# Two-layer transformer trunk with gated linear, differential and strided-group attention

A Trainium2 kernel in Tile, and a series of changes to it. Each change is traced through the code, then its result is given.

The kernel runs an even layer (differential attention and gated linear attention), an odd layer (three attention groups) and a convolutional gated FFN after each. Weights stream through three-slot `raw`, `hi` and `lo` tiles and are split into two F32R parts, and each output block of a large weight product is three matmul passes accumulated in one of eight PSUM banks. The Tensor engine executes in program order, while the Python heap `events`, driven by the estimated clock `now[0]`, interleaves attention steps between GEMM steps and so fixes that order. The other engines may be reordered within their data dependencies, which are tracked per tile. Short-lived tiles of the first layer share the nine slots of tag `t2`, each taken at the tile's first write and freed after its last access.

## The inputs

The reference program's inputs, by name, type and shape:

~~~text
x: float32 [1, 512, 1024]
norm_mix: float32 [2, 1024]
norm_ffn: float32 [2, 1024]
ev_w_in: float32 [1, 1024, 3088]
ev_w_a2: float32 [1, 16, 256]
ev_b_a: float32 [1, 256]
ev_gla_gain: float32 [1, 128]
ev_dq_gain: float32 [1, 64]
ev_dk_gain: float32 [1, 64]
ev_lq1: float32 [1, 64]
ev_lk1: float32 [1, 64]
ev_lq2: float32 [1, 64]
ev_lk2: float32 [1, 64]
ev_diff_gain: float32 [1, 128]
ev_w_out: float32 [1, 1024, 1024]
od_w_in: float32 [1, 1024, 4608]
od_q_gain: float32 [1, 128]
od_k_gain: float32 [1, 128]
od_w_out: float32 [1, 512, 1024]
ffn_w_up: float32 [2, 1024, 5632]
ffn_conv_w: float32 [2, 3, 1, 5632]
ffn_conv_b: float32 [2, 5632]
ffn_w_down: float32 [2, 2816, 1024]
~~~

## The kernel

This version passes the check below.

~~~python
import heapq
from contextlib import ExitStack
import numpy as np
import concourse.bass as bass
import concourse.tile as tile
from concourse import mybir
from concourse._compat import with_exitstack
F32 = mybir.dt.float32
F32R = mybir.dt.float32r
I32 = mybir.dt.int32
AF = mybir.ActivationFunctionType
ALU = mybir.AluOpType
AX = mybir.AxisListType
PSUM = bass.MemoryType.PSUM
P = 128
S = 512
D = 1024
DC = D // P
NT = S // P
DFF = 2816
NF = DFF // P
EPS = 1e-6
NEG = -1e30
C_ID, C_LT, C_SM = 0, P, 2 * P
C_KEEP = C_SM + 8
C_E0, C_E1, C_B, C_SU, C_W0, C_W1, C_W2, C_MC, C_MB, C_MC2, C_MD = (C_KEEP + i * P for i in range(11))
C_N = C_MD + P
def constants():
    i = np.arange(P)
    col, row = i[None, :], i[:, None]
    same = (row // 64) == (col // 64)
    c = np.zeros((P, C_N), np.float32)
    c[:, C_ID:C_ID + P] = np.eye(P)
    c[:, C_E0:C_E0 + P] = np.where((col < 64) & (row <= col), -1 / 16, 0)
    c[:, C_E1:C_E1 + P] = np.where(col < 64, np.where((row > col) & (row < 64), 1 / 16, 0),
                                   np.where((row >= 64) & (row <= col), -1 / 16, 0))
    c[:, C_B:C_B + P] = np.where(same & (row <= col), 1 / 16, 0)
    c[:, C_SU:C_SU + P] = np.where(row > col, 1 / 16, 0)
    c[:, C_MC:C_MC + P] = c[:, C_MC2:C_MC2 + P] = np.where(col > row, NEG, 0)
    c[:, C_MB:C_MB + P] = np.where(col < row, NEG, 0)
    c[:, C_MD:C_MD + P] = np.where((row % 4 == col % 4) & (col <= row), 0, NEG)
    c[:, C_LT:C_LT + P] = np.where(row <= col, 1, 0)
    c[:, C_SM + 0] = 1 / 16
    c[:, C_SM + 1] = np.where(i < 64, 1 / 16, 0)
    c[:, C_SM + 2] = np.where(i < 64, 1, 0)
    c[:, C_SM + 3] = np.where(i < 64, 0.125, 0)
    c[:, C_SM + 4] = np.where(i < 64, 0, 0.125)
    c[:, C_SM + 5] = 1.0
    c[:, C_SM + 6] = EPS
    return c
@with_exitstack
def trunk_kernel(ctx: ExitStack, tc: tile.TileContext, x, norm_mix, norm_ffn, ev_w_in, ev_w_a2, ev_b_a,
                 ev_gla_gain, ev_dq_gain, ev_dk_gain, ev_lq1, ev_lk1, ev_lq2, ev_lk2, ev_diff_gain, ev_w_out,
                 od_w_in, od_q_gain, od_k_gain, od_w_out, ffn_w_up, ffn_conv_w, ffn_conv_b, ffn_w_down,
                 consts, out):
    nc = tc.nc
    V, A, G, T = nc.vector, nc.scalar, nc.gpsimd, nc.tensor
    per = ctx.enter_context(tc.tile_pool(name="per", bufs=1))
    wp = ctx.enter_context(tc.tile_pool(name="wp", bufs=2))
    sm = ctx.enter_context(tc.tile_pool(name="sm", bufs=4))
    tmp = ctx.enter_context(tc.tile_pool(name="tmp", bufs=2))
    ps = ctx.enter_context(tc.tile_pool(name="ps", bufs=8, space=PSUM))
    dr = ctx.enter_context(tc.tile_pool(name="dr", bufs=1, space=bass.MemoryType.DRAM))
    ctx.enter_context(tc.manual_schedule(engines={T.engine}))
    def bank():
        return ps.tile([P, 512], F32, name="bank")
    LN_EXP = "natural_log_exp_and_others"
    A.preload_act_table_set(LN_EXP)
    cst = per.tile([P, C_KEEP], F32, name="cst")
    A.dma_start(cst[:, C_ID:C_ID + P], consts[:, C_ID:C_ID + P])
    ident = cst[:, C_ID:C_ID + P]
    ones = cst[:, C_SM + 5:C_SM + 6]
    def con(c0, n=P):
        return cst[:, c0:c0 + n]
    SLAB = 1088
    slabs = []
    def add(src, a, b):
        slabs.append((src, a, b))
    def rows(w, r0, nk, c0, n):
        return w[r0:r0 + nk * P, c0:c0 + n].rearrange("(k p) n -> p k n", p=P)
    loaded = []
    def load_next():
        src, a, b = slabs[len(loaded)]
        n = a * b
        raw = wp.tile([P, SLAB], F32, name="raw", bufs=3)
        hi = wp.tile([P, SLAB], F32R, name="hi", bufs=3)
        lo = wp.tile([P, SLAB], F32R, name="lo", bufs=3)
        nc.sync.dma_start(raw[:, :n].rearrange("p (a b) -> p a b", a=a), src)
        for c0 in range(0, n, SLAB):
            c1 = min(n, c0 + SLAB)
            A.activation(hi[:, c0:c1], raw[:, c0:c1], AF.Copy)
            V.tensor_tensor(out=lo[:, c0:c1], in0=raw[:, c0:c1], in1=hi.bitcast(F32)[:, c0:c1], op=ALU.subtract)
        v = [t[:, :n].rearrange("p (a b) -> p a b", a=a) for t in (hi, lo)]
        loaded.append(v)
    used = [0]
    def slab():
        i = used[0]
        used[0] += 1
        while len(loaded) < min(i + 3, len(slabs)):
            load_next()
        return loaded[i]
    w0, w1 = ev_w_in[0], od_w_in[0]
    def add_tok(w, c0, n):
        for k0 in range(0, DC, 2):
            add(rows(w, k0 * P, 2, c0, n), 2, n) if n == 512 else None
        if n != 512:
            for k0 in (0, 4):
                add(rows(w, k0 * P, 4, c0, n), 4, n)
    for c0, n in ((2576, 512), (1552, 512), (2064, 512), (0, 512), (1280, 272), (512, 512), (1024, 256)):
        add_tok(w0, c0, n)
    for r0 in (512, 0):
        for c0 in range(0, D, 256):
            add(rows(ev_w_out[0], r0, 4, c0, 256), 4, 256)
    LEAD = 2
    GROUPS = ((0, 8), (8, 8), (16, 6))
    def add_ffn(i):
        for gi, (f0, n) in enumerate(GROUPS):
            for j in range(f0 + (gi > 0), f0 + n + (gi < 2)):
                for half in (0, DFF):
                    add(rows(ffn_w_up[i], 0, 8, half + j * P, P), 8, P)
            for c in range(DC):
                add(rows(ffn_w_down[i], f0 * P, n, c * P, P), n, P)
    add_ffn(0)
    for g, kind in ((0, 0), (0, 1), (1, 0), (1, 1), (2, 0), (2, 1), (1, 2), (2, 2), (0, 2)):
        add_tok(w1, g * 1536 + kind * 512, 512)
    for c0 in range(0, D, 256):
        add(rows(od_w_out[0], 0, 4, c0, 256), 4, 256)
    add_ffn(1)
    xT = per.tile([P, DC, S], F32, name="xT")
    hhi = per.tile([P, DC, S], F32R, name="hhi")
    hlo = per.tile([P, DC, S], F32R, name="hlo")
    def split(hi, lo, src, gain):
        if gain is None:
            A.activation(hi, src, AF.Copy)
            V.tensor_tensor(out=lo, in0=src, in1=hi.bitcast(F32), op=ALU.subtract)
        else:
            A.activation(hi, src, AF.Copy, scale=gain)
            V.scalar_tensor_tensor(out=lo, in0=src, scalar=gain, in1=hi.bitcast(F32), op0=ALU.mult, op1=ALU.subtract)
    def rsqrt(dst, ss, scale):
        shape = list(dst.shape)
        a = sm.tile(shape, F32, name=f"rs_a{shape[1]}")
        y = sm.tile(shape, F32, name=f"rs_y{shape[1]}")
        u = sm.tile(shape, F32, name=f"rs_u{shape[1]}")
        V.tensor_scalar(a, ss, scale, EPS, ALU.mult, ALU.add)
        A.activation(y, a, AF.Ln)
        A.activation(y, y, AF.Exp, scale=-0.5)
        V.tensor_tensor(out=u, in0=y, in1=y, op=ALU.mult)
        V.scalar_tensor_tensor(out=u, in0=u, scalar=-0.5, in1=a, op0=ALU.mult, op1=ALU.mult)
        V.scalar_tensor_tensor(out=dst, in0=u, scalar=1.5, in1=y, op0=ALU.add, op1=ALU.mult)
    def to_h(c, gain):
        split(hhi[:, c], hlo[:, c], xT[:, c], gain[:, c:c + 1])
    sqacc = [None]
    def sumsq(c, first):
        if first:
            sqacc[0] = per.tile([P, S], F32, name="sqacc", tag="row", bufs=1)
            A.activation(sqacc[0], xT[:, c], AF.Square)
        else:
            sq = tmp.tile([P, S], F32, name="sq")
            A.activation(sq, xT[:, c], AF.Square)
            V.tensor_tensor(out=sqacc[0], in0=sqacc[0], in1=sq, op=ALU.add)
    def rstd_of(cols):
        n = len(cols)
        pb = bank()
        for i, v in enumerate(cols):
            T.matmul(pb[:, i:i + 1], v, ones, start=(i == 0), stop=(i == n - 1))
        r = per.tile([P, n], F32, name=f"rstd{n}", bufs=2)
        rsqrt(r, pb[:, :n], 1.0 / D)
        return r
    def rstd_rows(r):
        pb = bank()
        for t in range(NT):
            T.matmul(pb[:, t * P:(t + 1) * P], r[:, t:t + 1].to_broadcast([P, P]), ident, start=(t == 0), stop=(t == NT - 1))
        bc = per.tile([P, S], F32, name="rstd_bc", tag="row", bufs=1)
        A.activation(bc, pb, AF.Copy)
        return bc
    prm = per.tile([P, 40], F32, name="prm")
    gmix = [prm[:, 8 * i:8 * i + 8] for i in range(2)]
    gffn = [prm[:, 16 + 8 * i:24 + 8 * i] for i in range(2)]
    g_gla = prm[:, 32:33]
    g_diff = prm[:, 33:34]
    g_odd = prm[:, 34:35]
    g_dqk = prm[:, 36:37]
    conv = [per.tile([P, 4, 2 * NF], F32, name=f"conv{i}") for i in range(2)]
    lam = per.tile([P, 1], F32, name="lam")
    def masked(out, sc, mask, nm):
        V.tensor_tensor_reduce(out=out, in0=sc, in1=mask, scale=-1.0, scalar=3e38, op0=ALU.add, op1=ALU.min,
                               accum_out=nm)
    rstd = per.tile([P, NT], F32, name="rstd4", bufs=2)
    now = [0.0]
    events = []
    count = [0]
    def at(delay, fn, tag):
        count[0] += 1
        heapq.heappush(events, (now[0] + delay, count[0], tag, fn))
    def fire():
        while events and events[0][0] <= now[0]:
            heapq.heappop(events)[3]()
    def pe(us):
        now[0] += us
    def run(steps):
        for us in steps:
            pe(us)
            fire()
    def drain(tag):
        while any(e[2] == tag for e in events):
            e = heapq.heappop(events)
            now[0] = max(now[0], e[0])
            e[3]()
    PASS = 0.216 / 512
    def tok_gemm(n, lhs, evict, before=None):
        ps = [bank() for _ in range(NT)]
        nsl = 4 if n == 512 else 2
        kper = DC // nsl
        for s in range(nsl):
            whi, wlo = slab()
            if before is not None:
                before(s)
            for t in range(NT):
                for k in range(kper):
                    kc = s * kper + k
                    for j, (a, b) in enumerate(((hhi, whi), (hhi, wlo), (hlo, whi))):
                        T.matmul(ps[t][:, :n], lhs(a[:, kc], t), b[:, k, :n],
                                 start=(kc == 0 and j == 0), stop=(kc == DC - 1 and j == 2))
                if s == nsl - 1:
                    evict(t, ps[t])
                yield 3 * kper * n * PASS
    def nat(v, t):
        return v[:, t * P:(t + 1) * P]
    def feat_gemm(nk, ncol, rhi, rlo, evict):
        whi, wlo = slab()
        for d in range(ncol // P):
            ps = bank()
            for k in range(nk):
                for j, (w, r) in enumerate(((whi, rhi), (wlo, rhi), (whi, rlo))):
                    T.matmul(ps, w[:, k, d * P:(d + 1) * P], r(k), start=(k == 0 and j == 0),
                             stop=(k == nk - 1 and j == 2))
            evict(d, ps)
            yield 3 * nk * 512 * PASS
    def add_x(d, ps):
        V.tensor_tensor(out=xT[:, d], in0=xT[:, d], in1=ps, op=ALU.add)
    def heads(v, n=4):
        return v.rearrange("p (h d) -> p h d", h=n)
    def norm_scale(src, nh, r=None):
        sq = tmp.tile([P, S], F32, name="sq")
        if r is None:
            V.tensor_tensor(out=sq, in0=src, in1=src, op=ALU.mult)
        else:
            A.activation(sq, src, AF.Square, scale=r)
        ss = sm.tile([P, nh], F32, name=f"ss{nh}")
        V.tensor_reduce(out=ss, in_=heads(sq, nh), axis=AX.X, op=ALU.add)
        rr = sm.tile([P, nh], F32, name=f"rr{nh}")
        rsqrt(rr, ss, nh / 512)
        if r is not None:
            V.tensor_scalar(rr, rr, r, None, ALU.mult)
        return rr
    def transposes(src):
        pt = bank()
        for h in range(4):
            T.transpose(pt[:, h * P:(h + 1) * P], src[:, h * P:(h + 1) * P], ident)
        pe(0.43)
        return heads(pt)
    def qk_evict(dst, gain, nh, r, tag, then=None):
        def f(t, ps):
            rr = norm_scale(ps, nh, r(t))
            qn = tmp.tile([P, S], F32, name="qn", bufs=3)
            V.tensor_tensor(out=heads(qn, nh), in0=heads(ps, nh),
                            in1=rr.unsqueeze(2).to_broadcast([P, nh, 512 // nh]), op=ALU.mult)
            def tr():
                pt = transposes(qn)
                if gain is None:
                    A.activation(dst[:, :, t * P:(t + 1) * P], pt, AF.Copy)
                else:
                    A.activation(dst[:, :, t * P:(t + 1) * P], pt, AF.Copy, scale=gain)
                if then is not None:
                    then(t)
            at(6.5 + t, tr, tag)
        return f
    def scaled(dst, r, c0=0, n=512, then=None):
        def f(t, ps):
            A.activation(dst[:, t, c0:c0 + n], ps[:, :n], AF.Copy, scale=r(t))
            if then is not None:
                then(t)
        return f
    def r0(t):
        return rstd[:, t:t + 1]
    with tc.tile_pool(name="m0", bufs=1) as m0, tc.tile_pool(name="t0", bufs=2) as t0:
        def t8(name, dt=F32):
            return m0.tile([P, 4, 512], dt, name=name, tag="t8", bufs=8)
        def t2(shape, name):
            return t0.tile(shape, F32, name=name, tag="t2", bufs=9)
        xh = [t8(f"xh{i}") for i in range(2)]
        xv = x[0].rearrange("(t p) d -> p t d", p=P)
        rowsa = t2([16, P], "rowsa")
        A.dma_start(rowsa, norm_mix.rearrange("l (c p) -> (l c) p", p=P))
        for i in range(4):
            nc.sync.dma_start(xh[i // 2][:, :, i % 2 * 256:i % 2 * 256 + 256], xv[:, :, i * 256:(i + 1) * 256])
            if i < 3:
                load_next()
        rb, lqk, tr4 = t2([P, P], "rb"), t2([P, 4, 64], "lqk"), t2([P, 4, P], "tr4")
        wide = m0.tile([P, 4 * P], F32, name="wide")
        tri = m0.tile([P, 4, P], F32R, name="tri")
        ct = [t2([2 * NF, 4, P], f"ct{i}") for i in range(2)]
        V.memset(rb, 0.0)
        def load_params():
            L = nc.sync
            L.dma_start(cst[:, P:], consts[:, P:C_KEEP])
            L.dma_start(tr4, consts[:, C_E0:C_W0].rearrange("p (a b) -> p a b", a=4))
            L.dma_start(rb[0:16], norm_ffn.rearrange("l (c p) -> (l c) p", p=P))
            for i, a in enumerate((ev_gla_gain, ev_diff_gain, od_q_gain, od_k_gain)):
                L.dma_start(rb[16 + i:17 + i], a)
            for m in range(2):
                L.dma_start(rb[20:21, 64 * m:64 * m + 64], ev_dq_gain)
                L.dma_start(rb[21:22, 64 * m:64 * m + 64], ev_dk_gain)
            L.dma_start(wide, consts[:, C_W0:C_MC + P])
            for i, a in enumerate((ev_lq1, ev_lk1, ev_lq2, ev_lk2)):
                L.dma_start(lqk[:, i], a.to_broadcast([P, 64]))
            for i in range(2):
                L.dma_start(ct[i][:, 0:3], ffn_conv_w[i, :, 0].rearrange("q (c p) -> c q p", p=P))
                L.dma_start(ct[i][:, 3], ffn_conv_b[i].rearrange("(c p) -> c p", p=P))
        def prepare_params():
            pp = bank()
            T.transpose(pp[:, :P], rb, ident)
            pe(0.1)
            V.tensor_copy(prm[:, 16:38], pp[:, :22])
            V.tensor_scalar(prm[:, 34:35], prm[:, 34:35], prm[:, 35:36], float(P) ** -0.5, ALU.mult, ALU.mult)
            V.tensor_scalar(prm[:, 36:37], prm[:, 36:37], prm[:, 37:38], 0.125, ALU.mult, ALU.mult)
            V.tensor_scalar(prm[:, 33:34], prm[:, 33:34], 1.0 - (0.8 - 0.6), None, ALU.mult)
            V.tensor_copy(tri, tr4)
            lp = t2([P, 2, 64], "lp")
            le = t2([P, 2], "le")
            lv = lqk.rearrange("p (m q) d -> p m q d", q=2)
            V.tensor_tensor(out=lp, in0=lv[:, :, 0], in1=lv[:, :, 1], op=ALU.mult)
            V.tensor_reduce(out=le, in_=lp, axis=AX.X, op=ALU.add)
            A.activation(le, le, AF.Exp)
            V.tensor_scalar(lam, le[:, 0:1], le[:, 1:2], 0.8 - 0.6, ALU.subtract, ALU.add)
            for i in range(2):
                pc = bank()
                for q in range(4):
                    T.transpose(pc[:, q * 2 * NF:(q + 1) * 2 * NF], ct[i][:, q], ident[:2 * NF, :2 * NF])
                pe(0.3)
                V.tensor_copy(conv[i].rearrange("p q c -> p (q c)"), pc[:, :8 * NF])
        def first_rstd():
            ss = t2([P, NT, 2], "ss")
            for i in range(2):
                for t in range(NT):
                    junk = tmp.tile([P, S], F32, name="sq")
                    A.activation(junk, xh[i][:, t], AF.Square, accum_out=ss[:, t, i:i + 1])
            sst = t2([P, NT], "sst")
            V.tensor_reduce(out=sst, in_=ss, axis=AX.X, op=ALU.add)
            rsqrt(rstd, sst, 1.0 / D)
        def x_chunks(pair):
            for c in (2 * pair, 2 * pair + 1):
                px = bank()
                for t in range(NT):
                    T.transpose(px[:, t * P:(t + 1) * P], xh[c // 4][:, t, c % 4 * P:c % 4 * P + P], ident)
                pe(0.43)
                split(hhi[:, c], hlo[:, c], px, gmix[0][:, c:c + 1])
                if c % 2:
                    A.activation(xT[:, c], px, AF.Copy)
                else:
                    V.tensor_copy(xT[:, c], px)
        pp = bank()
        T.transpose(pp[:, :16], rowsa, ident[:16, :16])
        V.tensor_copy(prm[:, :16], pp[:, :16])
        x_chunks(0)
        def before(s):
            if s < 3:
                x_chunks(s + 1)
            if s == 2:
                first_rstd()
                load_params()
                at(12.0, prepare_params, "params")
        bv, qT, kT, aqk, ag, ohi, olo, av = (t8("bv"), t8("qT"), t8("kT"), t8("aqk"), t8("ag"), t8("ohi", F32R),
                                             t8("olo", F32R), t8("av"))
        wa2 = m0.tile([32, 256], F32, name="wa2")
        V.memset(wa2, 0.0)
        G.dma_start(wa2[0:16], ev_w_a2[0])
        G.dma_start(wa2[16:17], ev_b_a)
        ar = m0.tile([P, NT, 32], F32, name="ar")
        V.memset(ar, 0.0)
        V.memset(ar[:, :, 16:17], 1.0)
        def head_norm(src, n, dst_hi, dst_lo, gain, gate, tag):
            rr = norm_scale(src, 4)
            if gate is not None:
                V.tensor_tensor(out=src, in0=src, in1=gate, op=ALU.mult)
            on = tmp.tile([P, S], F32, name="qn", bufs=3)
            V.tensor_tensor(out=heads(on), in0=heads(src), in1=rr.unsqueeze(2).to_broadcast([P, 4, P]), op=ALU.mult)
            def tr():
                split(dst_hi[:, :, n * P:(n + 1) * P], dst_lo[:, :, n * P:(n + 1) * P], transposes(on), gain)
            at(7.5, tr, tag)
        FILL = 1.2
        def diff_scores(i):
            n, h = divmod(i, 4)
            nk = (n + 1) * P
            pr, zs = [], []
            for m in range(2):
                sc = bank()
                rs = slice(64 * m, 64 * m + 64)
                T.matmul(sc[:, :nk], qT[rs, h, n * P:(n + 1) * P], kT[rs, h, :nk], start=True, stop=True)
                pe(4 * nk * PASS)
                nm = sm.tile([P, 1], F32, name="nm")
                p = t2([P, 512], f"p{m}")
                masked(p[:, :nk], sc[:, :nk], wide[:, 4 * P - nk:], nm)
                z = sm.tile([P, 1], F32, name=f"z{m}")
                A.activation(p[:, :nk], p[:, :nk], AF.Exp, bias=nm, scale=-1.0, accum_out=z)
                V.reciprocal(z, z)
                pr.append(p)
                zs.append(z)
            V.tensor_scalar(zs[1], zs[1], lam, None, ALU.mult)
            V.tensor_scalar(pr[1][:, :nk], pr[1][:, :nk], zs[1], None, ALU.mult)
            V.scalar_tensor_tensor(out=pr[0][:, :nk], in0=pr[0][:, :nk], scalar=zs[0], in1=pr[1][:, :nk],
                                   op0=ALU.mult, op1=ALU.subtract)
            at(5.5, lambda: diff_tr(n, h, pr[0]), "diff")
            if i < 15:
                at(FILL + 0.55 * (n + 1), lambda: diff_scores(i + 1), "diff")
        def diff_tr(n, h, w):
            nk = (n + 1) * P
            pt = bank()
            for j in range(n + 1):
                T.transpose(pt[:, j * P:(j + 1) * P], w[:, j * P:(j + 1) * P], ident)
            pe(0.107 * (n + 1))
            wT = t2([P, 512], "wT")
            A.activation(wT[:, :nk], pt[:, :nk], AF.Copy)
            at(2.5, lambda: diff_pv(n, h, wT), "diff")
        po = {}
        def diff_pv(n, h, wT):
            if h == 0:
                po[n] = bank()
            for j in range(n + 1):
                T.matmul(po[n][:, h * P:(h + 1) * P], wT[:, j * P:(j + 1) * P], bv[:, j, h * P:(h + 1) * P],
                         start=(h == 0 and j == 0), stop=(h == 3 and j == n))
            pe(0.218 * (n + 1))
            if h == 3:
                o = t0.tile([P, 512], F32, name="o")
                A.activation(o, po[n], AF.Copy)
                head_norm(o, n, ohi, olo, g_diff, None, "diff")
                if n == NT - 1:
                    at(0.5, lambda: gla_sums(0), "gla")
        def after_k(t):
            if t == NT - 1:
                at(1.0, lambda: diff_scores(0), "diff")
        la = m0.tile([P, NT, 2, 256], F32R, name="la")
        dd = m0.tile([P, NT, 8], F32, name="dd")
        St = m0.tile([P, 4, P], F32, name="St")
        Ss = m0.tile([P, 4, P], F32, name="Ss")
        scl = m0.tile([P, 4], F32, name="scl")
        V.memset(scl, 1.0)
        ltm = con(C_LT).bitcast(I32)[:, None, :].to_broadcast([P, 4, P])
        def agr_evict(t, ps):
            A.activation(ar[:, t, 0:16], ps[:, 256:272], AF.Copy, scale=r0(t))
            scaled(ag, r0, 256, 256)(t, ps)
            at(1.0, lambda: decay1(t), "gla")
        def decay1(t):
            pt = bank()
            T.transpose(pt[:32, :P], ar[:, t], ident)
            pe(0.1)
            arT = t0.tile([32, P], F32, name="arT", bufs=1)
            V.tensor_copy(arT, pt[:32, :P])
            at(2.0, lambda: decay2(t, arT), "gla")
        def decay2(t, arT):
            py = bank()
            T.matmul(py[:, :256], arT, wa2, start=True, stop=True)
            pe(0.43)
            ye = t2([P, 2, 256], "ye")
            y, e = ye[:, 0], ye[:, 1]
            A.activation(y, py[:, :256], AF.Copy)
            V.scalar_tensor_tensor(out=e, in0=y, scalar=-1.0, in1=y, op0=ALU.mult, op1=ALU.min)
            A.activation(e, e, AF.Exp)
            A.activation(e, e, AF.Ln, bias=1.0)
            y2 = t2([P, 4, 2, 64], "y2")
            for u in range(2):
                V.scalar_tensor_tensor(out=y2[:, :, u], in0=heads(y), scalar=0.0, in1=heads(e), op0=ALU.min,
                                       op1=ALU.subtract)
            split(heads(la[:, t, 0]), heads(la[:, t, 1]), y2[:, :, 0], None)
            at(4.0, lambda: decay3(t, y2), "gla")
        def decay3(t, y2):
            pd = bank()
            for h in range(4):
                T.matmul(pd[:, 2 * h:2 * h + 2], y2[:, h], con(C_SM, 2), start=(h == 0), stop=(h == 3))
            pe(0.3)
            A.activation(dd[:, t], pd[:, :8], AF.Exp)
        GTICK = 6.0
        def gla_sums(n):
            pe_, pb = bank(), bank()
            for b, q0 in ((pe_, 0), (pb, 2)):
                for u in range(2):
                    for m in range(2):
                        T.matmul(b[:, u * 256:u * 256 + 256], tri[:, q0 + u], la[:, n, m], start=(u == 0 and m == 0),
                                 stop=(u == 1 and m == 1))
            pe(0.87)
            ee = t2([P, 2, 4, 64], "ee")
            eb = t2([P, 2, 4, 64], "eb")
            A.activation(ee.rearrange("p a h d -> p (a h d)"), pe_, AF.Exp)
            A.activation(eb.rearrange("p a h d -> p (a h d)"), pb, AF.Exp)
            q = heads(aqk[:, n, 0:256])
            k = heads(aqk[:, n, 256:512])
            ks = t2([P, 4, 2, 64], "ks")
            qs = t2([P, 4, 2, 64], "qs")
            V.scalar_tensor_tensor(out=ks[:, :, 0], in0=ee[:, 0], scalar=con(C_SM + 2, 1), in1=k, op0=ALU.mult,
                                   op1=ALU.mult)
            V.tensor_tensor(out=ks[:, :, 1], in0=ee[:, 1], in1=k, op=ALU.mult)
            for u in range(2):
                V.scalar_tensor_tensor(out=qs[:, :, u], in0=eb[:, 0], scalar=con(C_SM + 3 + u, 1), in1=q,
                                       op0=ALU.mult, op1=ALU.mult)
            kd = None
            if n < NT - 1:
                kd = t2([P, 4, 2, 64], "kd")
                for u in range(2):
                    V.tensor_tensor(out=kd[:, :, u], in0=eb[:, 1], in1=k, op=ALU.mult)
            at(5.0, lambda: gla_tr(n, ks, qs, kd), "gla")
            if n < NT - 1:
                at(GTICK, lambda: gla_sums(n + 1), "gla")
        def gla_tr(n, ks, qs, kd):
            ksT = t2([P, 4, P], "ksT")
            qsT = t2([P, 4, P], "qsT")
            A.activation(ksT, transposes(ks.rearrange("p h a d -> p (h a d)")), AF.Copy)
            V.tensor_copy(qsT, transposes(qs.rearrange("p h a d -> p (h a d)")))
            at(3.0, lambda: gla_att(n, ksT, qsT, kd), "gla")
        def gla_att(n, ksT, qsT, kd):
            pa = bank()
            for h in range(4):
                T.matmul(pa[:, h * P:(h + 1) * P], ksT[:, h], qsT[:, h], start=(h == 0), stop=(h == 3))
            pe(0.87)
            att = t2([P, 4, P], "att")
            G.memset(att, 0.0)
            V.copy_predicated(out=att, mask=ltm, data=heads(pa))
            when_landed(lambda: gla_out(n, att, qsT, kd))
        landed = []
        waiting = []
        def when_landed(fn):
            if len(landed) == 2:
                at(3.0, fn, "gla")
            else:
                waiting.append(fn)
        def landing(t):
            if t == NT - 1:
                landed.append(1)
                if len(landed) == 2:
                    for i, fn in enumerate(waiting):
                        at(1.0 + 3 * i, fn, "gla")
        def gla_out(n, att, qsT, kd):
            po = bank()
            for h in range(4):
                hs = slice(h * P, (h + 1) * P)
                T.matmul(po[:, hs], att[:, h], av[:, n, hs], start=(h == 0), stop=(h == 3 and n == 0))
                if n > 0:
                    T.matmul(po[:, hs], qsT[:, h], Ss[:, h], start=False, stop=(h == 3))
            pe(0.87 if n == 0 else 1.75)
            o = t0.tile([P, 512], F32, name="o")
            A.activation(o, po, AF.Copy)
            if n < NT - 1:
                V.tensor_copy(scl[64:128, :], dd[64:128, n + 1].rearrange("p (h u) -> p h u", u=2)[:, :, 1])
                pv = bank()
                for h in range(4):
                    hs = slice(h * P, (h + 1) * P)
                    T.matmul(pv[:, hs], kd[:, h], av[:, n, hs], start=(h == 0), stop=(h == 3))
                pe(1.6)
                pvv = heads(pv)
                if n == 0:
                    V.tensor_copy(St, pvv)
                else:
                    for h in range(4):
                        V.scalar_tensor_tensor(out=St[:, h], in0=St[:, h], scalar=dd[:, n, 2 * h:2 * h + 1],
                                               in1=pvv[:, h], op0=ALU.mult, op1=ALU.add)
                for h in range(4):
                    V.tensor_scalar(Ss[:, h], St[:, h], scl[:, h:h + 1], None, ALU.mult)
            head_norm(o, n, oahi, oalo, g_gla, ag[:, n], "gla")
        def agr1_evict(t, ps):
            scaled(ag, r0, 0, 256)(t, ps)
            if t == NT - 1:
                A.activation(ag.rearrange("p t d -> p (t d)"), ag.rearrange("p t d -> p (t d)"), AF.Silu)
                tc.keep_in_program_order(A.preload_act_table_set(LN_EXP))
            landing(t)
        run(tok_gemm(512, nat, scaled(bv, r0), before))
        run(tok_gemm(512, nat, qk_evict(qT, g_dqk, 8, r0, "diff")))
        run(tok_gemm(512, nat, qk_evict(kT, None, 8, r0, "diff", after_k)))
        run(tok_gemm(512, nat, scaled(aqk, r0)))
        run(tok_gemm(272, nat, agr_evict))
        oahi, oalo = t8("oahi", F32R), t8("oalo", F32R)
        run(tok_gemm(512, nat, scaled(av, r0, then=landing)))
        run(tok_gemm(256, nat, agr1_evict))
        for half, (hi, lo) in enumerate(((ohi, olo), (oahi, oalo))):
            drain(("diff", "gla")[half])
            for c0 in range(0, DC, 2):
                def ev(d, ps, c0=c0, half=half):
                    add_x(c0 + d, ps)
                    if half == 1:
                        to_h(c0 + d, gffn[0])
                        sumsq(c0 + d, c0 + d == 0)
                run(feat_gemm(4, 256, lambda k: hi[:, k], lambda k: lo[:, k], ev))
    def ffn(i, done):
        with tc.tile_pool(name=f"f{i}", bufs=2) as fp:
            def up(j):
                whi, wlo = slab()
                ps = bank()
                for kc in range(DC):
                    for m, (w, r) in enumerate(((whi, hhi), (wlo, hhi), (whi, hlo))):
                        T.matmul(ps, w[:, kc], r[:, kc], start=(kc == 0 and m == 0),
                                 stop=(kc == DC - 1 and m == 2))
                pe(3 * DC * 512 * PASS)
                return ps
            def conv3(ps, j, name):
                u = fp.tile([P, S], F32, name="u" + name)
                c = fp.tile([P, S], F32, name="c" + name)
                V.tensor_tensor(out=u, in0=ps, in1=bc, op=ALU.mult)
                cw = [conv[i][:, q, j:j + 1] for q in range(4)]
                A.activation(c, u, AF.Identity, bias=cw[3], scale=cw[2])
                V.scalar_tensor_tensor(out=c[:, 1:], in0=u[:, :S - 1], scalar=cw[1], in1=c[:, 1:], op0=ALU.mult,
                                       op1=ALU.add)
                V.scalar_tensor_tensor(out=c[:, 2:], in0=u[:, :S - 2], scalar=cw[0], in1=c[:, 2:], op0=ALU.mult,
                                       op1=ALU.add)
                return c
            ghi, glo = {}, {}
            def gate(j, pg, pv):
                cg = conv3(pg, j, "g")
                cv = conv3(pv, NF + j, "v")
                silu = A.activation(cg, cg, AF.Silu)
                if j == NF - 1:
                    tc.keep_in_program_order(A.preload_act_table_set(LN_EXP))
                V.tensor_tensor(out=cv, in0=cg, in1=cv, op=ALU.mult)
                ghi[j] = fp.tile([P, S], F32R, name="ghi", bufs=10)
                glo[j] = fp.tile([P, S], F32R, name="glo", bufs=10)
                split(ghi[j], glo[j], cv, None)
            def chunk(j):
                pg = up(j)
                gate(j, pg, up(NF + j))
                fire()
            def down(gi):
                f0, n = GROUPS[gi]
                last = gi == len(GROUPS) - 1
                def part(c, w, ps, ks):
                    for k in ks:
                        for m, (a, b) in enumerate(((w[0], ghi), (w[1], ghi), (w[0], glo))):
                            T.matmul(ps, a[:, k], b[f0 + k], start=(k == 0 and m == 0), stop=(k == n - 1 and m == 2))
                    pe(3 * len(ks) * 512 * PASS)
                def end(c, ps):
                    add_x(c, ps)
                    if last:
                        done(c)
                first = min(LEAD, DC) if last else 0
                pend = []
                for c in range(first):
                    w, ps = slab(), bank()
                    part(c, w, ps, range(n - 1))
                    pend.append((c, w, ps))
                for c, w, ps in pend:
                    part(c, w, ps, (n - 1,))
                    end(c, ps)
                for c in range(first, DC):
                    w, ps = slab(), bank()
                    part(c, w, ps, range(n))
                    fire()
                    end(c, ps)
            p0 = up(0), up(NF)
            r = rstd_of([nat(sqacc[0], t) for t in range(NT)])
            p1 = up(1), up(NF + 1)
            bc = rstd_rows(r)
            gate(0, *p0)
            gate(1, *p1)
            for gi, (f0, n) in enumerate(GROUPS):
                for j in range(f0 + (1 if gi else 2), f0 + n + (gi < 2)):
                    chunk(j)
                down(gi)
            drain("out")
    def done0(c):
        to_h(c, gmix[1])
        sumsq(c, c == 0)
    ffn(0, done0)
    def v1(v, t):
        return v.rearrange("p (l r) -> p r l", r=4)[:, t]
    views = (nat, v1, v1)
    rs8 = [None]
    def make_rs8(s):
        if s == 2:
            rs8[0] = rstd_of([views[g](sqacc[0], t) for g in range(2) for t in range(NT)])
    def rs1(g, t):
        i = min(g, 1) * NT + t
        return rs8[0][:, i:i + 1]
    with tc.tile_pool(name="m1", bufs=1) as m1:
        def t8(name, dt=F32):
            return m1.tile([P, 4, 512], dt, name=name, tag="t8", bufs=4)
        st0 = m1.tile([P, NT, 2, 4], F32, name="st0")
        st12 = m1.tile([P, NT, 2, 2, 4], F32, name="st12")
        st = [st0, st12[:, :, 0], st12[:, :, 1]]
        masks = m1.tile([P, 3, P], F32, name="masks")
        nc.sync.dma_start(masks, consts[:, C_MB:].rearrange("p (a b) -> p a b", a=3))
        PR = [m1.tile([P, 4, 7, P], F32, name="PR0")] + [m1.tile([P, 4, NT, P], F32, name=f"PR{g}") for g in (1, 2)]
        vts = [m1.tile([P, NT, 512], F32, name=f"vt{g}") for g in range(3)]
        fac = []
        weighed = set()
        def probs(dst, sc, g, t, h):
            nk = sc.shape[1]
            m = masks[:, 2] if g == 2 else masks[:, 2 - nk // P:2].rearrange("p a b -> p (a b)")
            nm = st[g][:, t, 0, h:h + 1]
            masked(dst, sc, m, nm)
            A.activation(dst, dst, AF.Exp, bias=nm, scale=-1.0, accum_out=st[g][:, t, 1, h:h + 1])
        def scores(g, t, q, k):
            ts = slice(t * P, (t + 1) * P)
            if g == 0:
                nk = P if t == 0 else 2 * P
                for hp in range(2):
                    sc = bank()
                    for h in range(2):
                        o = h * 256
                        T.matmul(sc[:, o:o + nk], q[:, 2 * hp + h, ts], k[:, 2 * hp + h, (t + 1) * P - nk:(t + 1) * P],
                                 start=(h == 0), stop=(h == 1))
                    pe(8 * nk * PASS)
                    for h in range(2):
                        b0 = max(0, 2 * t - 1)
                        dst = PR[0][:, 2 * hp + h, b0:b0 + nk // P].rearrange("p b k -> p (b k)")
                        probs(dst, sc[:, h * 256:h * 256 + nk], 0, t, 2 * hp + h)
            else:
                sc = bank()
                for h in range(4):
                    hs = slice(h * P, (h + 1) * P)
                    T.matmul(sc[:, hs], q[:, h, ts], k[:, h, ts], start=(h == 0), stop=(h == 3))
                pe(0.87)
                for h in range(4):
                    probs(PR[g][:, h, t], sc[:, h * P:(h + 1) * P], g, t, h)
            if t < NT - 1:
                at(5.0, lambda: scores(g, t + 1, q, k), "scores")
            elif g == 2:
                factors()
        def factors():
            by_tok = "(t p) c -> p t c"
            by_res = "(l r) c -> l r c"
            d12 = dr.tile([S, 16], F32, name="d12")
            s12 = m1.tile([P, NT, 2, 2, 4], F32, name="s12")
            G.dma_start(d12.rearrange(by_res, r=4), st12.rearrange("p t g a h -> p t (g a h)"))
            G.dma_start(s12.rearrange("p t g a h -> p t (g a h)"), d12.rearrange(by_tok, p=P))
            sn = [st[0], s12[:, :, 0], s12[:, :, 1]]
            mx = m1.tile([P, NT, 4], F32, name="mx")
            V.tensor_tensor(out=mx, in0=sn[0][:, :, 0], in1=sn[1][:, :, 0], op=ALU.min)
            V.tensor_tensor(out=mx, in0=mx, in1=sn[2][:, :, 0], op=ALU.min)
            eg = m1.tile([P, 3, NT, 4], F32, name="eg")
            ef = m1.tile([P, NT, 2, 4], F32, name="ef")
            for g in range(3):
                V.tensor_tensor(out=eg[:, g], in0=mx, in1=sn[g][:, :, 0], op=ALU.subtract)
            A.activation(eg.rearrange("p g t h -> p (g t h)"), eg.rearrange("p g t h -> p (g t h)"), AF.Exp)
            den = m1.tile([P, NT, 4], F32, name="den")
            dt = m1.tile([P, NT, 4], F32, name="dt")
            V.tensor_tensor(out=den, in0=eg[:, 0], in1=sn[0][:, :, 1], op=ALU.mult)
            for g in (1, 2):
                V.tensor_tensor(out=dt, in0=eg[:, g], in1=sn[g][:, :, 1], op=ALU.mult)
                V.tensor_tensor(out=den, in0=den, in1=dt, op=ALU.add)
            V.reciprocal(den, den)
            V.tensor_tensor(out=eg[:, 0], in0=eg[:, 0], in1=den, op=ALU.mult)
            for g in (1, 2):
                V.tensor_tensor(out=ef[:, :, g - 1], in0=eg[:, g], in1=den, op=ALU.mult)
            e12 = dr.tile([S, 8], F32, name="e12")
            f12 = m1.tile([P, NT, 2, 4], F32, name="f12")
            G.dma_start(e12.rearrange(by_tok, p=P), ef.rearrange("p t g h -> p t (g h)"))
            G.dma_start(f12.rearrange("p t g h -> p t (g h)"), e12.rearrange(by_res, r=4))
            fac.extend((eg[:, 0], f12[:, :, 0], f12[:, :, 1]))
            for i in range(12):
                at(19.0 + 3.0 * i, lambda i=i: weigh((1, 2, 0)[i // 4], i % 4), "weigh")
        def weigh(g, h):
            nb = 7 if g == 0 else 4
            for b in range(nb):
                t = (b + 1) // 2 if g == 0 else b
                V.tensor_scalar(PR[g][:, h, b], PR[g][:, h, b], fac[g][:, t, h:h + 1], None, ALU.mult)
            def tr():
                for b0 in range(0, nb, 4):
                    n = min(4, nb - b0)
                    pt = bank()
                    for b in range(n):
                        T.transpose(pt[:, b * P:(b + 1) * P], PR[g][:, h, b0 + b], ident)
                    pe(0.107 * n)
                    A.activation(PR[g][:, h, b0:b0 + n].rearrange("p b k -> p (b k)"), pt[:, :n * P], AF.Copy)
                weighed.add((g, h))
            at(1.5, tr, "weigh")
        def pv(groups, h):
            po = bank()
            blocks = [(g, b) for g in groups for b in range(7 if g == 0 else 4)]
            for i, (g, b) in enumerate(blocks):
                t, kb = ((b + 1) // 2, b // 2) if g == 0 else (b, b)
                T.matmul(po[:, t * P:(t + 1) * P], vts[g][:, kb, h * P:(h + 1) * P], PR[g][:, h, b], start=(i == 0),
                         stop=(i == len(blocks) - 1))
            pe(0.218 * len(blocks))
            return po
        def pv12(h):
            if not {(1, h), (2, h)} <= weighed:
                at(2.0, lambda: pv12(h), "pv")
                return
            po = pv((1, 2), h)
            A.activation(oacc[:, h].rearrange("p (l r) -> p r l", r=4), po.rearrange("p (r l) -> p r l", r=4), AF.Copy)
        def after_k(g, q, k):
            def f(t):
                if t == NT - 1:
                    at(1.0, lambda: scores(g, 0, q, k), "scores")
            return f
        for g in range(3):
            q, k = t8("q"), t8("k")
            def r1(t, g=g):
                return rs1(g, t)
            run(tok_gemm(512, views[g], qk_evict(q, g_odd, 4, r1, "scores"), make_rs8 if g == 0 else None))
            run(tok_gemm(512, views[g], qk_evict(k, None, 4, r1, "scores", after_k(g, q, k))))
        oacc = m1.tile([P, 4, S], F32, name="oacc")
        for g in (1, 2, 0):
            if g == 0:
                drain("scores")
                for h in range(4):
                    at(3.0 + 4 * h, lambda h=h: pv12(h), "pv")
            run(tok_gemm(512, views[g], scaled(vts[g], lambda t, g=g: rs1(g, t))))
        drain("weigh")
        drain("pv")
        o1hi, o1lo = t8("o1hi", F32R), t8("o1lo", F32R)
        for h in range(4):
            po = pv((0,), h)
            V.tensor_tensor(out=oacc[:, h], in0=oacc[:, h], in1=po, op=ALU.add)
            split(o1hi[:, h], o1lo[:, h], oacc[:, h], None)
        for c0 in range(0, DC, 2):
            def ev1(d, ps, c0=c0):
                add_x(c0 + d, ps)
                to_h(c0 + d, gffn[1])
                sumsq(c0 + d, c0 + d == 0)
            run(feat_gemm(4, 256, lambda k: o1hi[:, k], lambda k: o1lo[:, k], ev1))
    ov = out[0].rearrange("(t p) d -> p t d", p=P)
    def done1(c):
        def tr():
            pt = bank()
            for t in range(NT):
                T.transpose(pt[:, t * P:(t + 1) * P], xT[:, c, t * P:(t + 1) * P], ident)
            pe(0.43)
            yo = tmp.tile([P, NT, P], F32, name="qn", bufs=3)
            A.activation(yo, pt.rearrange("p (t d) -> p t d", t=NT), AF.Copy)
            A.dma_start(ov[:, :, c * P:(c + 1) * P], yo)
        at(2.0, tr, "out")
    ffn(1, done1)
_INS = ['x', 'norm_mix', 'norm_ffn', 'ev_w_in', 'ev_w_a2', 'ev_b_a', 'ev_gla_gain', 'ev_dq_gain', 'ev_dk_gain',
        'ev_lq1', 'ev_lk1', 'ev_lq2', 'ev_lk2', 'ev_diff_gain', 'ev_w_out', 'od_w_in', 'od_q_gain', 'od_k_gain',
        'od_w_out', 'ffn_w_up', 'ffn_conv_w', 'ffn_conv_b', 'ffn_w_down']
_OUTS = [((1, 512, 1024), 'float32')]
def kernel(**inputs):
    import numpy as _np
    import concourse.bacc as _bacc
    import concourse.tile as _tile
    from concourse import mybir as _mybir
    from concourse.bass_utils import run_bass_kernel_spmd as _run
    nc = _bacc.Bacc("TRN2", target_bir_lowering=False, num_devices=1)
    arrays, args = {}, []
    for name in _INS + ['consts']:
        a = constants() if name == 'consts' else _np.ascontiguousarray(inputs[name])
        arrays[f"in_{name}_dram"] = a
        args.append(nc.dram_tensor(f"in_{name}_dram", a.shape, _mybir.dt.from_np(a.dtype), kind="ExternalInput").ap())
    for i, (shape, dtype) in enumerate(_OUTS):
        dt = _mybir.dt.from_np(_np.dtype(dtype))
        args.append(nc.dram_tensor(f"out_{i}_dram", shape, dt, kind="ExternalOutput").ap())
    with _tile.TileContext(nc) as tc:
        trunk_kernel(tc, *args)
    r = _run(nc, [arrays], core_ids=[0])
    got = tuple(r.results[0][f"out_{i}_dram"] for i in range(len(_OUTS)))
    return got[0]
~~~

## The check

Each version is built for the chip and then run in the instruction-level simulator with its race detector on. The run must end, and the outputs must be finite and agree with the reference within bounds. A version can fail by a data race (a PSUM bank conflict among them), a semaphore race, a deadlock, NaN or inf, wrong values, a read of memory that it has not written, or a refusal by the build. The simulator fills memory that was never written with NaN and refuses most reads of bytes that still belong to an earlier tile. Tile gives a tile its slot at its first write; tiles of one tag take their slots in the order in which the code first writes them, while other ready work may be reordered; a deadlock over slots is found when the kernel is built.

## Change 1, to the kernel above

~~~diff
--- before.py
+++ after.py
@@ -479,7 +479,7 @@
                 T.matmul(pd[:, 2 * h:2 * h + 2], y2[:, h], con(C_SM, 2), start=(h == 0), stop=(h == 3))
             pe(0.3)
             A.activation(dd[:, t], pd[:, :8], AF.Exp)
-        GTICK = 6.0
+        GTICK = 5.5
         def gla_sums(n):
             pe_, pb = bank(), bank()
             for b, q0 in ((pe_, 0), (pb, 2)):
@@ -569,7 +569,7 @@
             scaled(ag, r0, 0, 256)(t, ps)
             if t == NT - 1:
                 A.activation(ag.rearrange("p t d -> p (t d)"), ag.rearrange("p t d -> p (t d)"), AF.Silu)
-                tc.keep_in_program_order(A.preload_act_table_set(LN_EXP))
+                A.preload_act_table_set(LN_EXP)
             landing(t)
         run(tok_gemm(512, nat, scaled(bv, r0), before))
         run(tok_gemm(512, nat, qk_evict(qT, g_dqk, 8, r0, "diff")))
~~~

The change shortens `GTICK` from 6.0 to 5.5 and removes the `tc.keep_in_program_order` wrapper from the `LN_EXP` preload in `agr1_evict`. Two things are to be checked: whether the preload still runs after the `AF.Silu` over `ag` and before the activations that need `LN_EXP`, and whether the `t2` tiles can still take their nine slots in the order of their first writes without a circular wait.

`A.preload_act_table_set(LN_EXP)` names no tile, and its use before `cst` is unwrapped too. Without the wrapper it may land elsewhere on the Scalar engine. The Trainium skill (ScalarE: Activation LUTs) says a back-end pass puts a table load before every activation that needs one, so `AF.Silu` and each `AF.Exp` get their set and only load time moves. The data is ordered by `ag`: `landing(t)` stands below the Silu, and `gla_out` is queued only after both landings.

`gla_tr(n)` is queued 5.0 after `gla_sums(n)` and `gla_sums(n + 1)` 5.5 after it. Stepping `now[0]` gives sums 0, tr 0, sums 1, att 0, out 0, tr 1, sums 2, att 1, tr 2, sums 3, out 1.

The peak is sums 3: `kd`, `qsT`, `att` of 1 and `kd`, `ksT`, `qsT` of 2 hold six slots; `ee`, `eb`, `ks` make nine, and `ee` is last read before `qs` is first written. `T` follows the same order, so the earliest unscheduled line always finds its inputs and a slot.

Verdict: it passes the check.

Result: the version passed the check.

## Change 2, to the kernel above

~~~diff
--- before.py
+++ after.py
@@ -467,19 +467,9 @@
             V.scalar_tensor_tensor(out=e, in0=y, scalar=-1.0, in1=y, op0=ALU.mult, op1=ALU.min)
             A.activation(e, e, AF.Exp)
             A.activation(e, e, AF.Ln, bias=1.0)
-            y2 = t2([P, 4, 2, 64], "y2")
-            for u in range(2):
-                V.scalar_tensor_tensor(out=y2[:, :, u], in0=heads(y), scalar=0.0, in1=heads(e), op0=ALU.min,
-                                       op1=ALU.subtract)
-            split(heads(la[:, t, 0]), heads(la[:, t, 1]), y2[:, :, 0], None)
-            at(4.0, lambda: decay3(t, y2), "gla")
-        def decay3(t, y2):
-            pd = bank()
-            for h in range(4):
-                T.matmul(pd[:, 2 * h:2 * h + 2], y2[:, h], con(C_SM, 2), start=(h == 0), stop=(h == 3))
-            pe(0.3)
-            A.activation(dd[:, t], pd[:, :8], AF.Exp)
-        GTICK = 6.0
+            V.scalar_tensor_tensor(out=y, in0=y, scalar=0.0, in1=e, op0=ALU.min, op1=ALU.subtract)
+            split(la[:, t, 0], la[:, t, 1], y, None)
+        GTICK = 5.5
         def gla_sums(n):
             pe_, pb = bank(), bank()
             for b, q0 in ((pe_, 0), (pb, 2)):
@@ -549,7 +539,16 @@
             o = t0.tile([P, 512], F32, name="o")
             A.activation(o, po, AF.Copy)
             if n < NT - 1:
-                V.tensor_copy(scl[64:128, :], dd[64:128, n + 1].rearrange("p (h u) -> p h u", u=2)[:, :, 1])
+                pd = bank()
+                for r in (0, 64):
+                    for j in range(16):
+                        i, h, m = j // 8, j // 2 % 4, j % 2
+                        T.matmul(pd[r:r + 64, 8 * i + 2 * h:8 * i + 2 * h + 2],
+                                 la.bitcast(F32)[:, n + i, m, 64 * h:64 * h + 64], con(C_SM, 2), start=(j == 0),
+                                 stop=(j == 15))
+                dd = t0.tile([P, 16], F32, name="dd")
+                A.activation(dd, pd[:, :16], AF.Exp)
+                V.tensor_copy(scl[64:128, :], dd[64:128, 8:16].rearrange("p (h u) -> p h u", u=2)[:, :, 1])
                 pv = bank()
                 for h in range(4):
                     hs = slice(h * P, (h + 1) * P)
@@ -560,7 +559,7 @@
                     V.tensor_copy(St, pvv)
                 else:
                     for h in range(4):
-                        V.scalar_tensor_tensor(out=St[:, h], in0=St[:, h], scalar=dd[:, n, 2 * h:2 * h + 1],
+                        V.scalar_tensor_tensor(out=St[:, h], in0=St[:, h], scalar=dd[:, 2 * h:2 * h + 1],
                                                in1=pvv[:, h], op0=ALU.mult, op1=ALU.add)
                 for h in range(4):
                     V.tensor_scalar(Ss[:, h], St[:, h], scl[:, h:h + 1], None, ALU.mult)
~~~

The change drops `y2` and `decay3`, computes `dd` inside `gla_out` from `la`, and sets `GTICK` to 5.5. Two things are to be checked: whether the matmuls into `pd` accumulate both parts of `la` in every column and both partition halves under their `start` flags, and whether the new order of `t2` first writes lets every tile get a slot alongside the fixed `T` order.

In `pd`, `r` selects partitions 0-63 or 64-127, and `j` runs over 16 matmuls: eight column pairs, each with `m` 0 then 1. Only `j == 0` has `start`. The Trainium skill (PSUM) says this clears written-bits over the whole bank but only in the quadrants written, so the start at `r` 64 leaves quadrants 0 and 1 alone. Each pair's first matmul then overwrites and its second adds. All 128 partitions and 16 columns are written before `AF.Exp`; columns 0-7 hold token block `n` and 8-15 block `n + 1`, the ones the later lines read.

In `decay2`, `ye` is now written and last read within one call. `gla_tr(n)` is queued at 5.0, before `gla_sums(n + 1)` at 5.5. The fullest point is `gla_sums(3)`, emitted after `gla_tr(2)` and before `gla_out(1)`: `kd`, `qsT`, `att` of 1 and `kd`, `ksT`, `qsT` of 2 hold six slots. `ee`, `eb`, `ks` make nine, and `ee` is last read before `qs` is first written. The new `dd` has its own tag, 2 x 64 bytes. Code order, which `T` follows, therefore always has a slot.

Verdict: it passes the check.

Result: the version passed the check.

## Change 3, on top of change 1

~~~diff
--- before.py
+++ after.py
@@ -569,7 +569,7 @@
             scaled(ag, r0, 0, 256)(t, ps)
             if t == NT - 1:
                 A.activation(ag.rearrange("p t d -> p (t d)"), ag.rearrange("p t d -> p (t d)"), AF.Silu)
-                A.preload_act_table_set(LN_EXP)
+                tc.keep_in_program_order(A.preload_act_table_set(LN_EXP))
             landing(t)
         run(tok_gemm(512, nat, scaled(bv, r0), before))
         run(tok_gemm(512, nat, qk_evict(qT, g_dqk, 8, r0, "diff")))
~~~

The change puts the `tc.keep_in_program_order` wrapper back around the `LN_EXP` preload in `agr1_evict`, leaving `GTICK` at 5.5. Two things are to be checked: whether the preload stays between the `AF.Silu` over `ag` and the later `AF.Exp` activations, and whether the order of `gla_sums` events at the 5.5 spacing lets each `t2` tile get its slot without a circular wait.

The wrapped preload stands directly under the `AF.Silu` over `ag`, in the branch `t == NT - 1` of the last `agr1_evict`. `landing(t)` comes after it, and only that call queues the waiting `gla_out(0)`, whose `head_norm` uses `AF.Ln` and `AF.Exp`. In program order the preload is therefore behind the Silu and ahead of those functions. It names no tile, and program order only ties it to earlier lines, so it can close no circle. A table load is also placed before any activation that needs one.

At 5.5, `gla_out(0)` is followed by `gla_tr(1)` and `gla_sums(2)`, which charge 0.86 and 0.87, so `gla_sums(3)` is due 7.23 after `gla_out(0)` ends. The `tr` of its `head_norm` is due at 7.5 and follows; `tr` writes no `t2` tile.

When `gla_sums(3)` is emitted, `gla_out(1)` is pending: `kd`, `qsT`, `att` of 1 and `kd`, `ksT`, `qsT` of 2 occupy six slots. `ee`, `eb` and `ks` fill nine; `ee` has its last reader before `qs` is first written. `gla_out(1)` then frees three. No first write waits for a later line.

Verdict: it passes the check.

Result: the version passed the check.

## Change 4, to the kernel above

~~~diff
--- before.py
+++ after.py
@@ -461,8 +461,8 @@
             py = bank()
             T.matmul(py[:, :256], arT, wa2, start=True, stop=True)
             pe(0.43)
-            ye = t2([P, 2, 256], "ye")
-            y, e = ye[:, 0], ye[:, 1]
+            y = t0.tile([P, 256], F32, name="y", bufs=1)
+            e = t0.tile([P, 256], F32, name="e", bufs=1)
             A.activation(y, py[:, :256], AF.Copy)
             V.scalar_tensor_tensor(out=e, in0=y, scalar=-1.0, in1=y, op0=ALU.mult, op1=ALU.min)
             A.activation(e, e, AF.Exp)
~~~

The change replaces the shared `t2` tile `ye` in `decay2` with separate single-buffered `t0` tiles `y` and `e`. Two things are to be checked: whether the two added tiles fit in SBUF beside the `per`, `wp`, `sm`, `tmp`, `m0` and `t0` allocations, and whether each call's `y` and `e` are released before the next call's first write without a circular wait.

The Trainium skill (SBUF) gives 224 KiB active per partition less 16 KiB of DMA scratch: about 208 KiB, at most 212,992 usable bytes. Counting slots, with small tiles padded to 32 bytes, `per` takes 53,984, `wp` 39,168, `sm` 1,664, `tmp` 10,240 and `m0` 83,616, of which eight `t8` slots are 65,536. At most 24,320 bytes remain for `t0`.

In `t0`, nine `t2` slots of 2,048 bytes take 18,432, two `o` slots 4,096 and `arT` 512: 23,040 in all. The new `y` and `e` are `[P, 256]` in `F32`, 1,024 bytes each with `bufs=1`. Taking `ye` out of the tag saves nothing, because nine slots remain and their size is still set by other 2,048-byte tiles. The request becomes 25,088 bytes, at least 768 more than remain.

Reuse of `y` and `e` would be orderly. Both are written and last read inside one `decay2(t)`, the last reads being the two `V.scalar_tensor_tensor` calls into `y2`, so the next call's first write waits only on earlier lines. The break is space: the pool `t0` cannot be placed.

Verdict: the build refuses it.

Result: the version was refused by the build.

~~~text
ValueError: Not enough space for pool "t0" with 24.5 kb per partition, max_allocated=0 in MemoryType.SB. There was 23.59375 kb per partition left
  Pool allocated at kernel.py:286
  line 850, in kernel: trunk_kernel(tc, *args)
~~~

## Change 5, on top of change 2

~~~diff
--- before.py
+++ after.py
@@ -469,7 +469,7 @@
             A.activation(e, e, AF.Ln, bias=1.0)
             V.scalar_tensor_tensor(out=y, in0=y, scalar=0.0, in1=e, op0=ALU.min, op1=ALU.subtract)
             split(la[:, t, 0], la[:, t, 1], y, None)
-        GTICK = 5.5
+        GTICK = 7.0
         def gla_sums(n):
             pe_, pb = bank(), bank()
             for b, q0 in ((pe_, 0), (pb, 2)):
~~~

The change lengthens `GTICK` from 5.5 to 7.0, spacing the `gla_sums` calls further apart in the event order. Two things are to be checked: whether the resulting order of first writes to `t2` tiles lets every tile get one of the nine slots under the fixed `T` order, and whether each `gla_out` reads the `Ss` left by the preceding `gla_out` before overwriting it.

Each `gla_sums(n)` before the last queues `gla_tr(n)` at 5.0 and `gla_sums(n + 1)` at 7.0 from the same `now[0]`, so the transposes are always emitted first. Stepping the clock gives sums 0, tr 0, sums 1, att 0, out 0, tr 1, sums 2, att 1, out 1, tr 2, sums 3, att 2, tr 3, out 2.

At sums 2 the slots hold `kd`, `ksT`, `qsT` of 1; `ee` ends before `qs` begins, so `eb`, `ks`, `qs` and `kd` of 2 make seven. Then `att` of 1 beside five others makes six. `gla_out(1)` frees three before `gla_sums(3)`, which starts from three. The maximum of seven is below nine, so the order fixed for `T` never meets a missing slot.

`Ss` is one `m0` tile. `gla_out(n)` for `n > 0` first issues `T.matmul(po[:, hs], qsT[:, h], Ss[:, h], ...)` and, for `n` below 3, later overwrites `Ss` by `V.tensor_scalar`. The calls are emitted as 0, 1, 2, 3, so each read depends on the preceding call's write, and each overwrite waits for that read.

Verdict: it passes the check.

Result: the version passed the check.

## Change 6, on top of change 1

~~~diff
--- before.py
+++ after.py
@@ -479,7 +479,7 @@
                 T.matmul(pd[:, 2 * h:2 * h + 2], y2[:, h], con(C_SM, 2), start=(h == 0), stop=(h == 3))
             pe(0.3)
             A.activation(dd[:, t], pd[:, :8], AF.Exp)
-        GTICK = 5.5
+        GTICK = 6.0
         def gla_sums(n):
             pe_, pb = bank(), bank()
             for b, q0 in ((pe_, 0), (pb, 2)):
~~~

The change returns `GTICK` from 5.5 to 6.0, leaving the `LN_EXP` preload in `agr1_evict` without `tc.keep_in_program_order`. Two things are to be checked: whether the order of first writes to `t2` tiles at the 6.0 spacing lets every tile get a slot, and whether the preload is scheduled after the `AF.Silu` over `ag` and before the next activations that use `LN_EXP`.

At 6.0, `gla_tr(n)` at 5.0 still precedes `gla_sums(n + 1)`. After `gla_out(0)` come `gla_tr(1)` and `gla_sums(2)`, charging 0.86 and 0.87, so `gla_sums(3)` is due 7.73 after `gla_out(0)` ends, behind the `tr` of its `head_norm` at 7.5. That `tr` takes a bank and reads a `qn` tile; it writes nothing in `t2`.

`gla_sums(3)` comes after `gla_tr(2)` and before `gla_out(1)`. Live then are `kd`, `qsT`, `att` of 1 and `kd`, `ksT`, `qsT` of 2. `ee`, `eb`, `ks` bring nine; the write of `ks[:, :, 1]` is the last read of `ee`, and `qs` follows it. Without a tenth live tile in code order, which `T` follows, every first write gets a slot from lines already emitted.

The unwrapped preload has no operand in any tile, so nothing pins it under the `AF.Silu`. No value depends on its place: a table load is inserted before each activation whose set is not active. The Silu's result reaches `gla_out` through `ag`, and every `gla_out` is queued only after the `landing(t)` that stands below the Silu line.

Verdict: it passes the check.

Result: the version passed the check.
